# A change to a kernel

A Trainium2 kernel in Tile for eight cores. Each change is traced through the code before it is run; then its result is given, and at the end why.

## The inputs

From the reference program:

~~~python
D_MODEL = 1024
BATCH = 1
SEQ = 512
DEPTH = 2
CTX_LEN = 256
GRID_W = 64
MIX_WIDTH = D_MODEL
GLA_HEADS = 4
GLA_DV = MIX_WIDTH // 2 // GLA_HEADS
GLA_DK = GLA_DV // 2
GLA_RANK = 16
GLA_TAU = 16.0
GLA_CHUNK = 64
GLA_K_W = GLA_HEADS * GLA_DK
GLA_V_W = GLA_HEADS * GLA_DV
FOURIER_GROUPS = 4
FOURIER_WIDTH = MIX_WIDTH // 4
CONV_GROUPS = 4
CONV_WIDTH = MIX_WIDTH - GLA_V_W - FOURIER_WIDTH
CONV_K = 3
FFN_HIDDEN = -(-8 * D_MODEL // (3 * 256)) * 256
RMS_EPS = 1e-6
N_MOD = 6
STATE_COLS = GLA_K_W + GLA_V_W + 2 * GLA_RANK
IN_COLS = STATE_COLS + GLA_K_W + GLA_V_W + FOURIER_WIDTH + 3 * CONV_WIDTH
STATE_SPLITS = [GLA_K_W, GLA_K_W + GLA_V_W, GLA_K_W + GLA_V_W + GLA_RANK]
kernel_name = "hybrid_gla_fourier_conv_dit_block"
_drawn_inputs = setup_float32
def setup_float32(seed: int = 0) -> dict:
    key = jax.random.key(0)
    ks = jax.random.split(key, 24)
    f32 = jnp.float32
    D = D_MODEL
    def nrm(k, shape, scale):
        return jax.random.normal(k, shape, f32) * scale
    def gain(k, shape):
        return 1.0 + 0.05 * jax.random.normal(k, shape, f32)
    return {
        "x": nrm(ks[0], (BATCH, SEQ, D), 1.0),
        "c": nrm(ks[1], (BATCH, D), 1.0),
        "ctx": nrm(ks[2], (BATCH, CTX_LEN, D), 1.0),
        "c_ctx": nrm(ks[3], (D,), 1.0),
        "w_mod": nrm(ks[4], (DEPTH, D, N_MOD * D), 0.5 * D ** -0.5),
        "b_mod": nrm(ks[5], (DEPTH, N_MOD * D), 0.02),
        "g_mix_pre": gain(ks[6], (DEPTH, D)),
        "g_mix_post": gain(ks[7], (DEPTH, D)),
        "g_ffn_pre": gain(ks[8], (DEPTH, D)),
        "g_ffn_post": gain(ks[9], (DEPTH, D)),
        "w_in": nrm(ks[10], (DEPTH, D, IN_COLS), D ** -0.5),
        "w_dec_f": nrm(ks[11], (DEPTH, GLA_RANK, GLA_K_W), GLA_RANK ** -0.5),
        "b_dec_f": nrm(ks[12], (DEPTH, GLA_K_W), 0.1),
        "w_dec_b": nrm(ks[13], (DEPTH, GLA_RANK, GLA_K_W), GLA_RANK ** -0.5),
        "b_dec_b": nrm(ks[14], (DEPTH, GLA_K_W), 0.1),
        "gla_norm_w": gain(ks[15], (DEPTH, GLA_V_W)),
        "conv_w": nrm(ks[16], (DEPTH, CONV_K, CONV_WIDTH), CONV_K ** -0.5),
        "conv_b": nrm(ks[17], (DEPTH, CONV_WIDTH), 0.02),
        "w_out": nrm(ks[18], (DEPTH, MIX_WIDTH, D), MIX_WIDTH ** -0.5),
        "w_ffn_in": nrm(ks[19], (DEPTH, D, 2 * FFN_HIDDEN), D ** -0.5),
        "w_ffn_out": nrm(ks[20], (DEPTH, FFN_HIDDEN, D), FFN_HIDDEN ** -0.5),
    }
def setup_float32(seed=0):
    import zlib
    import numpy as np
    out = dict(_drawn_inputs(seed))
    spreads = {}
    factors = {'ctx': 2.79,
     'c_ctx': 4.06,
     'g_mix_post': 3.214,
     'g_ffn_post': 3.18,
     'b_dec_f': 4.914,
     'b_dec_b': 4.862,
     'gla_norm_w': 5.357,
     'conv_b': 8.0}
    for name, (base, spread) in spreads.items():
        noise = np.random.default_rng([zlib.crc32(name.encode()), seed]).standard_normal(out[name].shape)
        drawn = base * np.exp(spread * noise) if base else spread * noise
        out[name] = __import__('jax').numpy.asarray(drawn.astype(out[name].dtype))
    for name, factor in factors.items():
        out[name] = (out[name] * factor).astype(out[name].dtype)
    return out
def setup_inputs():
    return {k: jnp.asarray(v).astype(jnp.bfloat16) for k, v in setup_float32(0).items()}
~~~

## The kernel

This version passes the check below. Parts that the changes do not touch are left out, as marked.

~~~python
import math
from contextlib import nullcontext
import numpy as np
import ml_dtypes
import concourse.bass as bass
from concourse import mybir
from concourse.kernels.custom_comms.mesh import tile_mesh_einops_device
DT = mybir.dt
BF = DT.bfloat16
F32 = DT.float32
AF = mybir.ActivationFunctionType
OP = mybir.AluOpType
GROUPS = [list(range(8))]
ALL = ("core_a", "core_b", "hbm")
HEAD = ("core_a", "core_b")
EPS = 1e-6
KT = 8
NS = 22
def input_shard_spec():
    return {
        "x": (None, ALL, None),
        "ctx": (None, ALL, None),
        "w_dec_f": (None, None, HEAD),
        "b_dec_f": (None, HEAD),
        "w_dec_b": (None, None, HEAD),
        "b_dec_b": (None, HEAD),
        "conv_w": (None, None, ALL),
        "conv_b": (None, ALL),
    }
# ... lines 30 to 70 left out
def _dft512():
    n = np.arange(512)
    ang = 2 * np.pi * ((n[:, None] * n[None, :]) % 512) / 512
    t = np.stack([np.cos(ang), np.sin(ang)])
    t = t.reshape(2, 4, 128, 512).transpose(2, 0, 1, 3).reshape(128, 4096)
    return t.astype(ml_dtypes.bfloat16)
def _pos():
    n, dim, gw = 512, 1024, 64
    row = np.repeat(np.arange(n // gw), gw).astype(np.float32)
    col = np.tile(np.arange(gw), n // gw).astype(np.float32)
    q = dim // 4
    fr = (1.0 / (10000.0 ** (np.arange(q, dtype=np.float32) / q))).astype(np.float32)
    def enc(v):
        a = (v[:, None] * fr[None, :]).astype(np.float32)
        return np.concatenate([np.sin(a), np.cos(a)], -1)
    pe = np.concatenate([enc(row), enc(col)], -1).astype(np.float32)
    return np.ascontiguousarray(pe.reshape(8, 64, 8, 128).transpose(0, 3, 2, 1)).reshape(8, 128, 512)
def kernel(tc, ins, outs):
    nc = tc.nc
# ... lines 90 to 94 left out
    V, S, T, G = nc.vector, nc.scalar, nc.tensor, nc.gpsimd
    def dma(o, i):
        nc.sync.dma_start(out=o, in_=i)
    with tc.sbuf_pool(name="sb", bufs=1) as sb, tc.sbuf_pool(name="wk", bufs=1) as wk, tc.psum_pool(
        name="ps", bufs=8
    ) as psp:
        def ps(shape, dtype=F32):
            return psp.tile(shape, dtype, name="pst", tag="ps")
        NCST = cst_np.shape[1]
        NC0 = coff["mid_f"][0]
        cst = sb.tile([128, NCST], BF, name="cst")
        dma(cst[:, 0:NC0], cst_d[:, 0:NC0])
        def C(nm):
            o, w = coff[nm]
            return cst[:, o : o + w]
        pid = nc.sync.partition_id()
        wm1 = [sb.tile([128, KT, 256], BF, name="wm1", tag="wm1"), None]
        wm2 = [sb.tile([128, KT, 512], BF, name="wm2", tag="wm2"), None]
        sent = []
        def coll(o, i, **kw):
            with tc.issue_after(sent[-1]) if sent else nullcontext():
                tile_mesh_einops_device(tc, o, i, replica_groups=GROUPS, stream=f"s{len(sent) % 8}", **kw)
            sent.append(
                next(
                    i
                    for i in reversed(nc.cur_bb.bb.instructions)
                    if isinstance(i, mybir.InstRemoteDMABroadcastHostgenTriggerAnt)
                )
            )
        hist, gates = [], []
        def after(d, i, why):
            tc.add_manual_dep(
                d.ins,
                i.ins.name,
                mybir.DependencyInfo(mybir.DependencyClass.Sync, mybir.DependencyReason.DATA),
                reason=why,
            )
        def gate(i):
            gates.append(i)
        def tdma(o, i, depth=3):
            d = nc.sync.dma_start(out=o, in_=i)
            if len(hist) >= depth:
                after(d, hist[-depth], "bound the weight loads in flight")
            while gates:
                after(d, gates.pop(), "keep the weight loads behind the exchanges")
            tc.keep_in_program_order(d)
            hist.append(d)
        def small(o, i):
            tc.keep_in_program_order(nc.sync.dma_start(out=o, in_=i))
        def load_mod1(l):
            for h in range(2):
                tdma(
                    wm1[l][:, 4 * h : 4 * h + 4, :],
                    ins["w_mod"][l, 512 * h : 512 * h + 512, bass.ds(pid * 256, 256)].rearrange(
                        "(k p) c -> p k c", p=128
                    ),
                )
        def load_mod2(l):
            for h in range(4):
                tdma(
                    wm2[l][:, 2 * h : 2 * h + 2, :],
                    ins["w_mod"][l, 256 * h : 256 * h + 256, bass.ds(2048 + pid * 512, 512)].rearrange(
                        "(k p) c -> p k c", p=128
                    ),
                )
        rows2 = sb.tile([16, 128], BF, name="rows2")
        rowsb = sb.tile([96, 128], BF, name="rowsb")
        nc.scalar.dma_start(out=rows2[0:8, :], in_=ins["c"][0, :].rearrange("(k p) -> k p", p=128))
        nc.scalar.dma_start(out=rows2[8:16, :], in_=ins["c_ctx"][:].rearrange("(k p) -> k p", p=128))
        G.dma_start(out=rowsb[:, :], in_=ins["b_mod"][:, :].rearrange("l (q p) -> (l q) p", p=128))
        load_mod1(0)
        xt = sb.tile([96, 1024], BF, name="xt", tag="xt")
# ... lines 167 to 169 left out
        pos = wk.tile([128, KT, 64], F32, name="pos", tag="big_x", bufs=2)
        dma(pos[:], pos_d[bass.ds(pid, 1), :, :].rearrange("o p (k t) -> (o p) k t", k=KT))
        rows = sb.tile([64, 128], BF, name="rows")
        rowsc = sb.tile([8, 32], BF, name="rowsc")
        gnw = sb.tile([128, 2, 4], BF, name="gnw")
        def load_small():
            for n, nm in enumerate(("g_mix_pre", "g_mix_post", "g_ffn_pre", "g_ffn_post")):
                G.dma_start(out=rows[16 * n : 16 * n + 16, :], in_=ins[nm][:, :].rearrange("l (k p) -> (l k) p", p=128))
        def load_conv():
            for l in range(2):
                small(rowsc[4 * l : 4 * l + 3, :], ins["conv_w"][l, :, :])
                small(rowsc[4 * l + 3 : 4 * l + 4, :], ins["conv_b"][l : l + 1, :])
        load_small()
        wA = [sb.tile([128, KT, 160], BF, name=f"wA{l}") for l in range(2)]
        wQ = [sb.tile([128, KT, 64], BF, name=f"wQ{l}") for l in range(2)]
        wC = [sb.tile([128, KT, 128], BF, name=f"wC{l}") for l in range(2)]
        wRt = sb.tile([128, KT, 512], BF, name="wR")
        wR = [wRt, wRt]
        wKQ = [sb.tile([128, 2, KT, 2, 64], BF, name=f"wKQ{l}") for l in range(2)]
        wOt = sb.tile([128, KT, 1024], BF, name="wO", tag="wO")
        wO = [wOt, wOt]
        wFt = sb.tile([128, KT, 704], BF, name="wF")
        wF = [wFt, wFt]
        w2t = sb.tile([128, NS, 1024], BF, name="w2")
        w2 = [w2t, w2t]
        wdec = [sb.tile([33, 128], BF, name=f"wdec{l}") for l in range(2)]
        for l in range(2):
            V.memset(wdec[l][0:32, :], 0.0)
        dft = sb.tile([128, 2, 4, 512], BF, name="dft")
        def load_in(l):
            w = ins["w_in"]
            hd = pid // 2
            def src(o, n):
                return w[l, :, bass.ds(o, n)].rearrange("(k p) c -> p k c", p=128)
            tdma(wC[l][:, :, 32:64], w[l, :, 768:800].rearrange("(k p) c -> p k c", p=128), 5)
            small(wdec[l][0:16, 0:64], ins["w_dec_f"][l, :, :])
            small(wdec[l][16:32, 64:128], ins["w_dec_b"][l, :, :])
            small(wdec[l][32:33, 0:64], ins["b_dec_f"][l : l + 1, :])
            small(wdec[l][32:33, 64:128], ins["b_dec_b"][l : l + 1, :])
            tdma(wC[l][:, :, 0:32], src(1824 + pid * 32, 32), 5)
            tdma(wC[l][:, :, 64:96], src(2080 + pid * 32, 32), 5)
            tdma(wC[l][:, :, 96:128], src(2336 + pid * 32, 32), 5)
            tdma(wA[l][:, :, 0:64], src(256 + pid * 64, 64), 5)
            tdma(wA[l][:, :, 64:128], src(hd * 64, 64), 5)
            tdma(wA[l][:, :, 128:160], src(1568 + pid * 32, 32), 5)
            tdma(wQ[l][:, :, :], src(800 + hd * 64, 64), 5)
        def dup_kq(l):
            for d in range(2):
                V.tensor_copy(wKQ[l][:, 0, :, d, :], wA[l][:, :, 64:128])
                V.tensor_copy(wKQ[l][:, 1, :, d, :], wQ[l][:, :, :])
        def load_r(l):
            for hh in range(4):
                tdma(
                    wR[l][:, 2 * hh : 2 * hh + 2, :],
                    ins["w_in"][l, 256 * hh : 256 * hh + 256, 1056:1568].rearrange("(k p) c -> p k c", p=128),
                )
        def load_dft(part):
            dd = dft_d[:, :].rearrange("p (a k n) -> p a k n", a=2, k=4)
            for a in (part,):
                for h in range(2):
                    tdma(dft[:, a, 2 * h : 2 * h + 2, :], dd[:, a, 2 * h : 2 * h + 2, :])
        def load_out(l):
            w = ins["w_out"]
            for h in range(2):
                hs = slice(512 * h, 512 * h + 512)
                tdma(wO[l][:, 6:8, hs], w[l, 768:1024, hs].rearrange("(q a) n -> q a n", a=2))
                tdma(wO[l][:, 4:6, hs], w[l, 512:768, hs].rearrange("(j p) n -> p j n", p=128))
            g = w[l, 0:512, :].rearrange("(q a) n -> q a n", a=4)
            for a in range(4):
                tdma(wO[l][:, a, :], g[:, a, :])
        FB = ((0, 128), (128, 128), (256, 96))
        def load_ffn(l):
            w = ins["w_ffn_in"]
            for k in range(0, KT, 4):
                for h in range(2):
                    tdma(
                        wF[l][:, k : k + 4, 352 * h : 352 * h + 352],
                        w[l, 128 * k : 128 * k + 512, bass.ds(2816 * h + pid * 352, 352)].rearrange(
                            "(k p) c -> p k c", p=128
                        ),
                    )
        def load_ffn2(l, js):
            w = ins["w_ffn_out"][l, :, :].rearrange("(R f) n -> R f n", R=8)
            for j in js:
                i, a = j // 8, j % 8
                b, n = FB[i]
                sv = w[:, b : b + n, :].rearrange("R (p a) n -> R p a n", p=16)
                tdma(w2[l][:, j, :], sv[:, :, a, :])
        load_in(0)
        NC1 = coff["dftc"][0]
        tdma(cst[:, NC0:NC1], cst_d[:, NC0:NC1])
        ident = C("ident")
        rp2 = ps([128, 16], BF)
        T.transpose(rp2[:], rows2[:], ident[0:16, 0:16])
        par2 = sb.tile([128, 16], F32, name="par2")
        V.tensor_copy(par2[:], rp2[:])
        bmod = sb.tile([128, 96], F32, name="bmod")
        e0 = sb.tile([128, 16], F32, name="e0")
        S.activation(e0[:], par2[:], AF.Tanh, scale=0.5)
        V.tensor_scalar(e0[:], e0[:], 0.5, 0.5, OP.mult, OP.add)
        sc = sb.tile([128, 2, KT], BF, name="sc")
        V.tensor_mul(sc[:].rearrange("p a k -> p (a k)"), e0[:], par2[:])
        par = sb.tile([128, 64], F32, name="par")
        cpar = sb.tile([32, 8], F32, name="cpar")
        def gain_params():
            rb = ps([128, 96], BF)
            T.transpose(rb[:], rowsb[:], ident[0:96, 0:96])
            V.tensor_copy(bmod[:], rb[:])
            rp = ps([128, 64], BF)
            T.transpose(rp[:], rows[0:64, :], ident[0:64, 0:64])
            V.tensor_copy(par[:], rp[:])
        def conv_params():
            rp = ps([32, 8], BF)
            T.transpose(rp[:], rowsc[:, :], ident[0:8, 0:8])
            V.tensor_copy(cpar[:], rp[:])
        res = sb.tile([128, KT, 96], F32, name="res")
        Hs = sb.tile([128, NS, 96], BF, name="Hs")
        hJ = sb.tile([128, KT, 96], BF, name="h")
        streams = {}
        for nm, tl, lo in (("c", 32, 0), ("x", 64, 32)):
            st = dict(nm=nm, tl=tl, lo=lo, T=8 * tl, nt=tl // 16, nch=tl // 8, si=1 if nm == "c" else 0)
            streams[nm] = st
            st["lra"] = sb.tile([33, 8 * tl], BF, name=f"lra_{nm}")
            ns = st["nch"] + (1 if nm == "c" else 0)
            st["ns"] = ns
            st["vblk"] = sb.tile([128, st["nt"], 128], BF, name=f"vblk_{nm}")
            st["d0"] = sb.tile([128, 64, ns], F32, name=f"d0_{nm}")
            st["h"] = hJ[:, :, lo : lo + tl]
        Yc = sb.tile([128, 2, 96], BF, name="Yc")
        Yf = sb.tile([128, 4, 96], BF, name="Yf")
        Yo = sb.tile([128, 4, 96], BF, name="Yo")
        sr = sb.tile([128, 4, 96], BF, name="sr")
        zero = sb.tile([128, 64], BF, name="zero")
# ... lines 303 to 308 left out
        modt = [sb.tile([128, 48, 2], F32, name=f"modt{l}") for l in range(2)]
        def mod_part(l, parts, later=False):
# ... lines 311 to 326 left out
            def send():
                ml = sb.tile([128, nt_ * 2], F32, name=f"ml{l}{parts[0]}")
                V.tensor_copy(ml[:], mp[:].rearrange("p q c -> p (q c)"))
                mg = sb.tile([128, 8, nt_ * 2], F32, name=f"mg{l}{parts[0]}")
                coll(mg[:], ml[:], repeat="R p f -> S p R f")
                return lambda: add(mg)
            def add(mg):
                q0 = 0
                for p, nq in zip(parts, nqs):
                    r0, nr = 16 * p, 8 * nq
                    V.tensor_tensor(
                        modt[l][:, r0 : r0 + nr, :].rearrange("p (R q) c -> p R q c", R=8),
                        mg[:, :, 2 * q0 : 2 * (q0 + nq)].rearrange("p R (q c) -> p R q c", c=2),
                        bmod[:, 48 * l + r0 : 48 * l + r0 + nr]
                        .rearrange("p (R q) -> p R q", R=8)
                        .unsqueeze(3)
                        .to_broadcast([128, 8, nq, 2]),
                        OP.add,
                    )
                    q0 += nq
            return send if later else send()
        def coefs(l, sub, what):
            m = modt[l]
            b = 24 * sub
            for si in (1, 0):
                if what == "pre":
                    A = sb.tile([128, KT], F32, name=f"cA{l}{si}{sub}")
# ... lines 354 to 357 left out
                else:
                    Gt = sb.tile([128, KT], F32, name=f"cG{l}{si}{sub}")
# ... lines 360 to 362 left out
        def over_t(ap, ks, tl):
            a = ap[:, ks]
            return a.unsqueeze(2).to_broadcast([128, a.shape[1], tl])
        def over_k(ap, ks):
            return ap.unsqueeze(1).to_broadcast([128, ks.stop - ks.start, ap.shape[1]])
        def halves(g):
            return (slice(0, 8),) if g["nm"] == "c" else (slice(0, 4), slice(4, 8))
        def big(g, nm):
            t = "c" if g["nm"] == "c" else "x"
            return wk.tile([128, KT, g["tl"]], BF, name=f"{nm}_{g['nm']}", tag=f"norm_{t}", bufs=2)
        def rsqrt(out, m, tl, nm):
            s = math.sqrt(0.375)
            y = wk.tile([128, tl], DT.int32, name=f"ry_{nm}")
            V.tensor_scalar(y[:], m.bitcast(DT.int32), -0.5, 1597463007.0, OP.mult, OP.add)
            yf = y[:].bitcast(F32)
            t = wk.tile([128, tl], F32, name=f"rt_{nm}")
            V.tensor_tensor(t[:], m, yf, OP.mult)
            V.scalar_tensor_tensor(t[:], t[:], s, yf, OP.mult, OP.mult)
            V.scalar_tensor_tensor(t[:], t[:], -1.25 / s, t[:], OP.add, OP.mult)
            V.scalar_tensor_tensor(out, t[:], 1.875, yf, OP.add, OP.mult)
        def rstd(sp, g, nm="rstd"):
            tl = g["tl"]
            r = wk.tile([128, tl], BF, name=f"{nm}_{g['nm']}")
            if lnexp[0]:
                t = wk.tile([128, tl], F32, name=f"ln_{g['nm']}")
                S.activation(t[:], sp[:], AF.Ln)
                S.activation(r[:], t[:], AF.Exp, scale=-0.5)
            else:
                rsqrt(r[:], sp[:], tl, g["nm"])
            return r
        def ln_exp(on):
            lnexp[0] = on
            if on:
                S.preload_act_table_set("natural_log_exp_and_others")
        def mean_sq(g, srcs):
            tl = g["tl"]
            sp = ps([128, tl])
            T.matmul(sp[:], C("eps")[0:2, :], C("one")[0:2, 0:tl], start=True, stop=False)
            sq = wk.tile([128, KT, tl], BF, name=f"sq_{g['nm']}", tag="sq_c" if g["nm"] == "c" else "sq_x")
            k0 = 0
            for src, n in srcs:
                S.activation(sq[:, k0 : k0 + n, :], src, AF.Square)
                for k in range(k0, k0 + n):
                    T.matmul(sp[:], C("ones"), sq[:, k, :], start=False, stop=(k == KT - 1))
                k0 += n
            return sp
        def cols(g, st):
            return slice(st["lo"] - g["lo"], st["lo"] - g["lo"] + st["tl"])
        def resv(g, ks=slice(0, 8)):
            return res[:, ks, g["lo"] : g["lo"] + g["tl"]]
        def post(g, l, sub, ysrc, last=None):
            ys = big(g, "ys")
            n = KT // len(ysrc)
            for i, y in enumerate(ysrc):
                ks = slice(n * i, n * i + n)
                for st in g["parts"]:
                    cs = cols(g, st)
                    V.tensor_tensor(
                        ys[:, ks, cs], y[:, :, cs], over_t(coef[l][st["si"], sub, "G"], ks, st["tl"]), OP.mult
                    )
            sp = mean_sq(g, [(y[:], n) for y in ysrc])
            yield
            r = rstd(sp, g)
            for ks in halves(g):
                V.tensor_tensor(ys[:, ks, :], ys[:, ks, :], over_k(r[:], ks), OP.mult)
                V.tensor_tensor(
                    resv(g, ks) if last is None else last[:, ks, :], resv(g, ks), ys[:, ks, :], OP.add
                )
            yield
        def pre_stats(g):
            return mean_sq(g, [(resv(g, ks), ks.stop - ks.start) for ks in halves(g)])
        def send_h(st, q, ks):
            hi = st["h"][:, ks, :]
            coll(
                st["H"][:, ks, :, :], hi, repeat="R p k t -> S p k R t")
        def pre(g, l, sub):
            sp = pre_stats(g)
            xs = big(g, "xs")
            for ks in halves(g):
                for st in g["parts"]:
                    cs = cols(g, st)
                    V.tensor_tensor(
                        xs[:, ks, cs], res[:, ks, st["lo"] : st["lo"] + st["tl"]],
                        over_t(coef[l][st["si"], sub, "A"], ks, st["tl"]), OP.mult,
                    )
            yield
            r = rstd(sp, g)
            for st in g["parts"]:
                cs = cols(g, st)
                st["H"] = sb.tile([128, KT, 8, st["tl"]], BF, name=f"H_{st['nm']}")
                for q, ks in enumerate(halves(st)):
                    V.tensor_tensor(xs[:, ks, cs], xs[:, ks, cs], over_k(r[:, cs], ks), OP.mult)
                    st["hi"] = V.tensor_tensor(
                        st["h"][:, ks, :], xs[:, ks, cs], over_t(coef[l][st["si"], sub, "B"], ks, st["tl"]), OP.add
                    )
                    send_h(st, q, ks)
            yield
        def mixer(st, l, state_only, started=None):
            nm, tl, Tn, nt, nch, ns = st["nm"], st["tl"], st["T"], st["nt"], st["nch"], st["ns"]
            H = st["H"]
            rpt = 128 // tl
            vblk = st["vblk"]
            def hk(k):
                return H[:, k, :, :]
            vt = wk.tile([128, nt, 64], BF, name=f"vt_{nm}")
            ut = wk.tile([128, nt, 32], BF, name=f"ut_{nm}")
            wid = 128 if state_only else 160
            c0, c1 = (32, 64) if state_only else (0, 128)
            t3 = ps([c1 - c0, Tn])
            for k in range(KT):
                i = T.matmul(t3[:], wC[l][:, k, c0:c1], hk(k), start=(k == 0), stop=(k == KT - 1))
                if k == 0 and started:
                    started(i)
            V.tensor_copy(st["lra"][0:32, :], t3[32 - c0 : 64 - c0, :])
            tps = []
            def tok(m):
                if m % 2 == 0:
                    tps.append(ps([128, 2, wid]))
                for k in range(KT):
                    T.matmul(
                        tps[-1][:, m % 2, :],
                        H[:, k, rpt * m : rpt * m + rpt, :].rearrange("p R t -> p (R t)"),
                        wA[l][:, k, 0:wid],
                        start=(k == 0),
                        stop=(k == KT - 1),
                    )
            tok(0)
            gp = ps([128, nt, 128])
            for m in range(nt):
                T.matmul(gp[:, m, :], st["lra"][:, 128 * m : 128 * m + 128], wdec[l][:], start=True, stop=True)
            lg = wk.tile([128, nt, 128], BF, name=f"lg_{nm}")
            S.activation(lg[:], gp[:], AF.Softplus, scale=-1.0)
            for m in range(1, nt):
                tok(m)
# ... lines 497 to 506 left out
                o = nch - 2 - 2 * m
                T.matmul(gl[64:128, o : o + 2], lg[:, m, 64:128], C("ind_b"), start=True, stop=True)
            e4 = wk.tile([128, nt, 2, 64], BF, name=f"e4_{nm}")
            S.activation(e4[:].rearrange("p m d c -> p m (d c)"), ul[:], AF.Exp)
            S.activation(
                st["d0"][:, :, 1:ns], gl[:, 0 : ns - 1].unsqueeze(1).to_broadcast([128, 64, ns - 1]), AF.Exp
            )
            for j, tp in enumerate(tps):
                sl = slice(2 * j, 2 * j + 2)
                V.tensor_copy(vblk[0:64, sl, 0:64], tp[0:64, :, 0:64])
                V.tensor_copy(vblk[64:128, sl, 64:128], tp[64:128, :, 0:64])
            for j, tp in enumerate(tps):
                sl = slice(2 * j, 2 * j + 2)
                V.tensor_tensor(
                    e4[:, sl], e4[:, sl], tp[:, :, 64:128].unsqueeze(2).to_broadcast([128, 2, 2, 64]), OP.mult
                )
            def proj(wi, scl):
                p_ = ps([128, Tn])
                for k in range(KT):
                    T.matmul(
                        p_[:],
                        wKQ[l][:, wi, k, :, :].rearrange("p d c -> p (d c)"),
                        hk(k),
                        start=(k == 0),
                        stop=(k == KT - 1),
                    )
                s_ = wk.tile([128, Tn], BF, name=f"kq{wi}_{nm}")
                S.activation(s_[:], p_[:], AF.Copy, scale=scl)
                return s_
            es = []
            def gexp(nmm, scales):
                gm = ps([128, Tn])
                for m in range(nt):
                    for d, dn in enumerate("fb"):
                        T.matmul(
                            gm[64 * d : 64 * d + 64, 128 * m : 128 * m + 128],
                            lg[:, m, 64 * d : 64 * d + 64],
                            C(f"{nmm}_{dn}"),
                            start=True,
                            stop=True,
                        )
                for sc_ in scales:
                    e = wk.tile([128, Tn], BF, name=f"ex{len(es)}_{nm}")
                    S.activation(e[:], gm[:], AF.Exp, scale=sc_)
                    es.append(e)
            if not state_only:
                P1 = sb.tile([128, 8, tl], BF, name=f"P1_{nm}")
                P2 = sb.tile([32, 8, tl], BF, name=f"P2_{nm}")
                P1f = P1[:].rearrange("p S t -> p (S t)")
                t3s = wk.tile([128, Tn], BF, name=f"t3s_{nm}")
                S.activation(t3s[:], t3[:], AF.Copy)
                for j, tp in enumerate(tps):
                    sl = slice(2 * j, 2 * j + 2)
                    S.activation(vt[:, sl, :], tp[:, :, 0:64], AF.Copy)
                    V.tensor_copy(ut[:, sl, :], tp[:, :, 128:160])
                ks = proj(0, 1.0)
                gexp("mid", (1.0, -1.0))
                z = wk.tile([32, Tn], BF, name=f"z_{nm}")
                ac = wk.tile([32, Tn], BF, name=f"ac_{nm}")
                cw = 4 * l
                V.tensor_tensor(z[:], t3s[64:96, :], t3s[96:128, :], OP.mult)
                V.tensor_scalar(ac[:], z[:], cpar[:, cw + 1 : cw + 2], cpar[:, cw + 3 : cw + 4], OP.mult, OP.add)
            yield
            ds = ps([128, 64, ns])
            init = c["sfin"] if nm == "x" else zero[:]
            T.matmul(ds[:, :, 0], C("ident"), init, start=True, stop=True)
            for n in range(nch):
                m, p0 = n // 2, 64 * (n % 2)
                for d in range(2):
                    sl = (n if d == 0 else nch - 1 - n) + 1
                    if sl < ns:
                        T.matmul(
                            ds[64 * d : 64 * d + 64, :, sl],
                            e4[:, m, d, :],
                            vblk[:, m, p0 : p0 + 64],
                            start=True,
                            stop=True,
                        )
            Sd = wk.tile([128, 64, ns], BF, name=f"S_{nm}")
            V.tensor_tensor_scan(
# ... lines 587 to 589 left out
                0.0,
                OP.mult,
                OP.add,
            )
            if nm == "c":
                st["sfin"] = Sd[:, :, ns - 1]
            if state_only:
                yield
                return
            qs = proj(1, 0.125)
            gexp("cum", (1.0,))
            qp, kn, qg = es
            V.tensor_tensor(kn[:], kn[:], ks[:], OP.mult)
            def a2a(dst, src, a, nmp):
                coll(
                dst, src, rearrange="R (p a) S t -> S (R p) a t", sizes={"a": a})
            own = slice(st["lo"], st["lo"] + tl)
            V.scalar_tensor_tensor(
                ac[:, 1:Tn], z[:, 0 : Tn - 1], cpar[:, cw : cw + 1], ac[:, 1:Tn], OP.mult, OP.add
            )
            V.scalar_tensor_tensor(
                ac[:, 0 : Tn - 1], z[:, 1:Tn], cpar[:, cw + 2 : cw + 3], ac[:, 0 : Tn - 1], OP.mult, OP.add
            )
            V.tensor_tensor(P2[:].rearrange("p S t -> p (S t)"), ac[:], t3s[0:32, :], OP.mult)
            a2a(Yc[:, :, own], P2[:], 2, "p3")
            V.tensor_tensor(qp[:], qp[:], qs[:], OP.mult)
            V.tensor_tensor(qg[:], qg[:], qs[:], OP.mult)
            yield
            Ps = []
            for d, dn in enumerate("fb"):
                sp = ps([128, nt, 128])
                for m in range(nt):
                    cs = slice(128 * m, 128 * m + 128)
# ... lines 623 to 629 left out
                P_ = wk.tile([128, nt, 128], BF, name=f"P{d}_{nm}")
                V.tensor_tensor(P_[:], sp[:], C(f"msk_{dn}").unsqueeze(1).to_broadcast([128, nt, 128]), OP.mult)
                Ps.append(P_)
            fo = ps([128, Tn])
            nf = 1 if nm == "x" else 2
            for a in range(2):
                for m in range(nt):
                    T.matmul(
                        fo[64 + 32 * a : 96 + 32 * a, :],
                        ut[:, m, :],
                        dft[:, a, m, 0 : 512 : nf],
                        start=(m == 0),
                        stop=(m == nt - 1),
                    )
            S.activation(P1f[64:128, :], fo[64:128, :], AF.Copy, scale=1.0 / math.sqrt(Tn * 64))
            a2a(Yf[:, :, own], P1[64:128, :, :], 4, "p0")
            yield
            op_, ob_ = ps([64, Tn]), ps([64, Tn])
            for n in range(nch):
                c2 = slice(64 * n, 64 * n + 64)
                T.matmul(ob_[:, c2], Sd[64:128, :, nch - 1 - n], qg[64:128, c2], start=True, stop=True)
            obs = wk.tile([64, Tn], F32, name=f"obs_{nm}", tag="big_c" if nm == "c" else "big_x", bufs=2)
            S.activation(obs[:], ob_[:], AF.Copy)
            for m in range(nt):
                cs = slice(128 * m, 128 * m + 128)
                T.matmul(op_[:, cs], vt[:, m, :], Ps[0][:, m, :], start=True, stop=False)
                T.matmul(op_[:, cs], vt[:, m, :], Ps[1][:, m, :], start=False, stop=False)
                for q in range(2):
                    n = 2 * m + q
                    c2 = slice(64 * n, 64 * n + 64)
                    T.matmul(op_[:, c2], Sd[0:64, :, n], qg[0:64, c2], start=False, stop=(q == 1))
            st["last"] = V.tensor_tensor(P1f[0:64, :], op_[:], obs[:], OP.add)
            a2a(Yo[:, :, own], P1[0:64, :, :], 4, "p2")
            yield
        def gate_r(g, l):
            nm, tl = g["nm"], g["tl"]
            own = slice(g["lo"], g["lo"] + tl)
            rp_ = ps([128, 4, tl])
            for a in range(4):
                for k in range(KT):
                    T.matmul(
                        rp_[:, a, :],
                        wR[l][:, k, a : 512 : 4],
                        hJ[:, k, own],
                        start=(k == 0),
                        stop=(k == KT - 1),
                    )
            gw = gnw[:, l, :].unsqueeze(2).to_broadcast([128, 4, tl])
            sg = wk.tile([128, 4, 96], BF, name="sg")[:, :, own]
            e = wk.tile([128, 4, 96], F32, name="re")[:, :, own]
            S.activation(e, rp_[:], AF.Exp, scale=-1.0)
            S.activation(e, e, AF.Ln, bias=1.0)
            S.activation(sg, e, AF.Exp, scale=-1.0)
            V.tensor_tensor(sr[:, :, own], rp_[:], gw, OP.mult)
            V.tensor_tensor(sr[:, :, own], sr[:, :, own], sg, OP.mult)
        class Acc:
            def __init__(self, g, nslot, w, rhs):
                self.g, self.n, self.w, self.rhs, self.seen = g, nslot, w, rhs, 0
                self.ys = [ps([128, ks.stop - ks.start, g["tl"]]) for ks in halves(g)]
            def add(self, part):
                for ks, y in zip(halves(self.g), self.ys):
                    for o in range(ks.start, ks.stop):
                        for n, k in enumerate(part):
                            T.matmul(
                                y[:, o - ks.start, :],
                                self.w[:, k, 128 * o : 128 * o + 128],
                                self.rhs(k),
                                start=(self.seen + n == 0 and o == ks.start),
                                stop=(self.seen + n == self.n - 1 and o == ks.stop - 1),
                            )
                self.seen += len(part)
        def mix_out(g, l, ysrc):
            nm, tl = g["nm"], g["tl"]
            own = slice(g["lo"], g["lo"] + tl)
            fp = ps([128, 2, tl])
            for j in range(2):
                for a in range(4):
                    T.matmul(
                        fp[:, j, :],
                        C("dftc")[:, 256 * a + 128 * j : 256 * a + 128 * j + 128],
                        Yf[:, a, own],
                        start=(a == 0),
                        stop=(a == 3),
                    )
            yf = wk.tile([128, 2, tl], BF, name=f"yf_{nm}")
            V.tensor_copy(yf[:], fp[:])
            yield
            yg = wk.tile([128, 4, 96], BF, name="yg")[:, :, 0:tl]
            def rhs(k):
                return yg[:, k, :] if k < 4 else yf[:, k - 4, :] if k < 6 else Yc[:, k - 6, own]
            acc = Acc(g, 8, wO[l], rhs)
            ysrc[:] = acc.ys
            acc.add([6, 7])
            sq = wk.tile([128, 4, 96], BF, name="osq")[:, :, 0:tl]
            S.activation(sq, Yo[:, :, own], AF.Square)
            sp = ps([128, tl])
            T.matmul(sp[:], C("eps")[0:2, :], C("one")[0:2, 0:tl], start=True, stop=False)
            for a in range(4):
                T.matmul(sp[:], C("blk32"), sq[:, a, :], start=False, stop=(a == 3))
            acc.add([4, 5])
            V.tensor_tensor(yg, Yo[:, :, own], sr[:, :, own], OP.mult)
            yield
            r = rstd(sp, g, "orstd")
            V.tensor_tensor(yg, yg, r[:].unsqueeze(1).to_broadcast([128, 4, tl]), OP.mult)
            acc.add([0, 1, 2, 3])
            yield
        def ffn_in(st, l, started=None):
            nm, tl, Tn = st["nm"], st["tl"], st["T"]
            H = st["H"]
            for i, M in enumerate((128, 128, 96)):
                if nm == "c":
                    both = ps([M, 2, Tn])
                    pa, pu = both[:, 0, :], both[:, 1, :]
                else:
                    pa, pu = ps([M, Tn])[:], ps([M, Tn])[:]
                for p_, base in ((pa, 0), (pu, 352)):
                    for k in range(KT):
                        mmi = T.matmul(
                            p_,
                            wF[l][:, k, base + 128 * i : base + 128 * i + M],
                            H[:, k, :, :],
# ... lines 751 to 756 left out
                e = wk.tile([M, Tn], F32, name=f"fe_{nm}", tag=f"big_{nm}", bufs=2)
                S.activation(e[:], pa, AF.Tanh, scale=0.5)
                V.scalar_tensor_tensor(e[:], e[:], 1.0, pa, OP.add, OP.mult)
                hp = sb.tile([M, 8, tl], BF, name=f"hp{i}_{nm}")
                V.scalar_tensor_tensor(
                    hp[:].rearrange("p S t -> p (S t)"), pu, 0.5, e[:], OP.mult, OP.mult
                )
                coll(
# ... lines 765 to 767 left out
        def ffn_acc(g, l):
            return Acc(g, NS, w2[l], lambda k: Hs[:, k, g["lo"] : g["lo"] + g["tl"]])
        HP = [list(range(8)), list(range(8, 16)), list(range(16, 22))]
        def warm(n):
            w = ps([128, 512])
            for _ in range(n):
                T.matmul(w[:], ident, dft[:, 0, 0, :], start=True, stop=True)
        def run():
# ... lines 776 to 779 left out
            with tc.issue_after(sent[-1]):
                for st in (c, x):
                    G.memset(st["lra"][32:33, :], 1.0)
                    G.memset(st["vblk"][:], 0.0)
                    G.memset(st["d0"][:], 0.0)
                G.memset(zero[:], 0.0)
# ... lines 786 to 791 left out
            for g, sp in ((gC, spc), (gX, spx)):
                r = rstd(sp, g)
                xs[g["nm"]] = big(g, "xs")
                for ks in halves(g):
                    V.tensor_tensor(xs[g["nm"]][:, ks, :], resv(g, ks), over_k(r[:], ks), OP.mult)
            S.preload_act_table_set("softplus")
            gain_params()
            add0()
            coefs(0, 0, "pre")
            for st in (c, x):
                st["H"] = sb.tile([128, KT, 8, st["tl"]], BF, name=f"H_{st['nm']}")
                xt_ = xs[st["nm"]]
                for q, ks in enumerate(halves(st)):
                    for op, wh, o in ((OP.mult, "A", xt_), (OP.add, "B", st["h"])):
                        hi = V.tensor_tensor(
                            o[:, ks, :], xt_[:, ks, :], over_t(coef[0][st["si"], 0, wh], ks, st["tl"]), op
# ... lines 808 to 811 left out
            load_mod2(0)
            load_conv()
            for l in range(2):
                small(gnw[:, l, :], ins["gla_norm_w"][l, :].rearrange("(q a) -> q a", a=4))
            load_dft(0)
            load_dft(1)
            tdma(cst[:, NC1:NCST], cst_d[:, NC1:NCST])
            load_r(0)
            load_out(0)
            dup_kq(0)
            def loads_x(i):
                load_ffn(0)
            mc, mx = mixer(c, 0, False), mixer(x, 0, False, loads_x)
            next(mc)
            next(mx)
            S.preload_act_table_set("exp_and_others")
            add1 = mod_part(0, [1])
            conv_params()
            next(mc)
# ... lines 831 to 843 left out
            wm1[1] = sb.tile([128, KT, 256], BF, name="wm1", tag="wm1")
            load_mod1(1)
            wm2[1] = sb.tile([128, KT, 512], BF, name="wm2", tag="wm2")
# ... lines 847 to 880 left out
            for p in HP:
                acc.add(p)
            pj = post(gJ, 0, 1, acc.ys)
            next(pj)
# ... lines 885 to 888 left out
            next(qj)
            gate_r(gX, 1)
            S.preload_act_table_set("softplus")
            def loads_1(i):
                gate(i)
                load_out(1)
                load_ffn(1)
                load_ffn2(1, range(3))
            mc, mx = mixer(c, 1, True), mixer(x, 1, False, loads_1)
            dup_kq(1)
            next(mc)
            next(mx)
            S.preload_act_table_set("exp_and_others")
            next(mc)
            next(mc)
            for _ in range(4):
                next(mx)
            gate(x["last"])
            load_ffn2(1, range(3, 11))
# ... lines 908 to 927 left out
            for p in HP:
                acc.add(p)
            xb = sb.tile([128, KT, 64], BF, name="xb")
            px = post(gX, 1, 1, acc.ys, xb)
            next(px)
            next(px)
            xo = sb.tile([64, 1024], BF, name="xo", tag="xt")
            og = sb.tile([64, 2, 8, 512], BF, name="og", tag="wO")
            for q in range(2):
                cs = slice(512 * q, 512 * q + 512)
                tp = ps([64, 512], BF)
                for k in range(4):
                    T.transpose(tp[:, 128 * k : 128 * k + 128], xb[:, 4 * q + k, :], ident)
                S.activation(xo[:, cs], tp[:], AF.Copy)
                coll(
                og[:, q], xo[:, cs], repeat="R t f -> S t R f")
                dma(out[0, :, cs].rearrange("(R t) f -> t R f", t=64), og[:, q])
        ET = mybir.EngineType
# ... lines 946 to 948 left out
~~~

## The check

Each version is built for the chip and then run in the instruction-level simulator with its race detector on. The run must end, and the outputs must be finite and agree with the reference within bounds. A version can fail by a data race, a semaphore race, a deadlock, NaN or inf, wrong values, a read of memory that it has not written, or a refusal by the build. The simulator fills memory that was never written with NaN and refuses most reads of bytes that still belong to an earlier tile. Tile gives a tile its slot at its first write; tiles of one tag take their slots in the order in which the code first writes them, while other ready work may be reordered; a deadlock over slots is found when the kernel is built.

## Change 1, to the kernel above

~~~diff
--- before.py
+++ after.py
@@ -180,12 +180,10 @@
                 small(rowsc[4 * l : 4 * l + 3, :], ins["conv_w"][l, :, :])
                 small(rowsc[4 * l + 3 : 4 * l + 4, :], ins["conv_b"][l : l + 1, :])
         load_small()
-        wA = [sb.tile([128, KT, 160], BF, name=f"wA{l}") for l in range(2)]
-        wQ = [sb.tile([128, KT, 64], BF, name=f"wQ{l}") for l in range(2)]
+        wA = [sb.tile([128, KT, 224], BF, name=f"wA{l}") for l in range(2)]
         wC = [sb.tile([128, KT, 128], BF, name=f"wC{l}") for l in range(2)]
         wRt = sb.tile([128, KT, 512], BF, name="wR")
         wR = [wRt, wRt]
-        wKQ = [sb.tile([128, 2, KT, 2, 64], BF, name=f"wKQ{l}") for l in range(2)]
         wOt = sb.tile([128, KT, 1024], BF, name="wO", tag="wO")
         wO = [wOt, wOt]
         wFt = sb.tile([128, KT, 704], BF, name="wF")
@@ -209,14 +207,10 @@
             tdma(wC[l][:, :, 0:32], src(1824 + pid * 32, 32), 5)
             tdma(wC[l][:, :, 64:96], src(2080 + pid * 32, 32), 5)
             tdma(wC[l][:, :, 96:128], src(2336 + pid * 32, 32), 5)
-            tdma(wA[l][:, :, 0:64], src(256 + pid * 64, 64), 5)
-            tdma(wA[l][:, :, 64:128], src(hd * 64, 64), 5)
-            tdma(wA[l][:, :, 128:160], src(1568 + pid * 32, 32), 5)
-            tdma(wQ[l][:, :, :], src(800 + hd * 64, 64), 5)
-        def dup_kq(l):
-            for d in range(2):
-                V.tensor_copy(wKQ[l][:, 0, :, d, :], wA[l][:, :, 64:128])
-                V.tensor_copy(wKQ[l][:, 1, :, d, :], wQ[l][:, :, :])
+            tdma(wA[l][:, :, 32:96], src(256 + pid * 64, 64), 5)
+            tdma(wA[l][:, :, 96:160], src(hd * 64, 64), 5)
+            tdma(wA[l][:, :, 0:32], src(1568 + pid * 32, 32), 5)
+            tdma(wA[l][:, :, 160:224], src(800 + hd * 64, 64), 5)
         def load_r(l):
             for hh in range(4):
                 tdma(
@@ -467,6 +461,7 @@
             vt = wk.tile([128, nt, 64], BF, name=f"vt_{nm}")
             ut = wk.tile([128, nt, 32], BF, name=f"ut_{nm}")
             wid = 128 if state_only else 160
+            v0 = wid - 128
             c0, c1 = (32, 64) if state_only else (0, 128)
             t3 = ps([c1 - c0, Tn])
             for k in range(KT):
@@ -482,7 +477,7 @@
                     T.matmul(
                         tps[-1][:, m % 2, :],
                         H[:, k, rpt * m : rpt * m + rpt, :].rearrange("p R t -> p (R t)"),
-                        wA[l][:, k, 0:wid],
+                        wA[l][:, k, 32 - v0 : 160],
                         start=(k == 0),
                         stop=(k == KT - 1),
                     )
@@ -513,26 +508,23 @@
             )
             for j, tp in enumerate(tps):
                 sl = slice(2 * j, 2 * j + 2)
-                V.tensor_copy(vblk[0:64, sl, 0:64], tp[0:64, :, 0:64])
-                V.tensor_copy(vblk[64:128, sl, 64:128], tp[64:128, :, 0:64])
+                V.tensor_copy(vblk[0:64, sl, 0:64], tp[0:64, :, v0 : v0 + 64])
+                V.tensor_copy(vblk[64:128, sl, 64:128], tp[64:128, :, v0 : v0 + 64])
             for j, tp in enumerate(tps):
                 sl = slice(2 * j, 2 * j + 2)
                 V.tensor_tensor(
-                    e4[:, sl], e4[:, sl], tp[:, :, 64:128].unsqueeze(2).to_broadcast([128, 2, 2, 64]), OP.mult
+                    e4[:, sl], e4[:, sl], tp[:, :, v0 + 64 : v0 + 128].unsqueeze(2).to_broadcast([128, 2, 2, 64]), OP.mult
                 )
-            def proj(wi, scl):
+            def proj():
                 p_ = ps([128, Tn])
                 for k in range(KT):
-                    T.matmul(
-                        p_[:],
-                        wKQ[l][:, wi, k, :, :].rearrange("p d c -> p (d c)"),
-                        hk(k),
-                        start=(k == 0),
-                        stop=(k == KT - 1),
-                    )
-                s_ = wk.tile([128, Tn], BF, name=f"kq{wi}_{nm}")
-                S.activation(s_[:], p_[:], AF.Copy, scale=scl)
-                return s_
+                    T.matmul(p_[:], wA[l][:, k, 96:224], hk(k), start=(k == 0), stop=(k == KT - 1))
+                kq = [wk.tile([128, Tn], BF, name=f"kq{i}_{nm}") for i in range(2)]
+                for d in range(2):
+                    S.activation(kq[0][64 * d : 64 * d + 64, :], p_[0:64, :], AF.Copy)
+                for d in range(2):
+                    V.tensor_scalar_mul(kq[1][64 * d : 64 * d + 64, :], p_[64:128, :], 0.125)
+                return kq
             es = []
             def gexp(nmm, scales):
                 gm = ps([128, Tn])
@@ -557,15 +549,15 @@
                 S.activation(t3s[:], t3[:], AF.Copy)
                 for j, tp in enumerate(tps):
                     sl = slice(2 * j, 2 * j + 2)
-                    S.activation(vt[:, sl, :], tp[:, :, 0:64], AF.Copy)
-                    V.tensor_copy(ut[:, sl, :], tp[:, :, 128:160])
-                ks = proj(0, 1.0)
+                    S.activation(vt[:, sl, :], tp[:, :, v0 : v0 + 64], AF.Copy)
+                    V.tensor_copy(ut[:, sl, :], tp[:, :, 0:32])
+                ks, qs = proj()
                 gexp("mid", (1.0, -1.0))
                 z = wk.tile([32, Tn], BF, name=f"z_{nm}")
                 ac = wk.tile([32, Tn], BF, name=f"ac_{nm}")
                 cw = 4 * l
                 V.tensor_tensor(z[:], t3s[64:96, :], t3s[96:128, :], OP.mult)
-                V.tensor_scalar(ac[:], z[:], cpar[:, cw + 1 : cw + 2], cpar[:, cw + 3 : cw + 4], OP.mult, OP.add)
+                G.tensor_scalar(ac[:], z[:], cpar[:, cw + 1 : cw + 2], cpar[:, cw + 3 : cw + 4], OP.mult, OP.add)
             yield
             ds = ps([128, 64, ns])
             init = c["sfin"] if nm == "x" else zero[:]
@@ -596,7 +588,6 @@
             if state_only:
                 yield
                 return
-            qs = proj(1, 0.125)
             gexp("cum", (1.0,))
             qp, kn, qg = es
             V.tensor_tensor(kn[:], kn[:], ks[:], OP.mult)
@@ -604,13 +595,13 @@
                 coll(
                 dst, src, rearrange="R (p a) S t -> S (R p) a t", sizes={"a": a})
             own = slice(st["lo"], st["lo"] + tl)
-            V.scalar_tensor_tensor(
+            G.scalar_tensor_tensor(
                 ac[:, 1:Tn], z[:, 0 : Tn - 1], cpar[:, cw : cw + 1], ac[:, 1:Tn], OP.mult, OP.add
             )
-            V.scalar_tensor_tensor(
+            G.scalar_tensor_tensor(
                 ac[:, 0 : Tn - 1], z[:, 1:Tn], cpar[:, cw + 2 : cw + 3], ac[:, 0 : Tn - 1], OP.mult, OP.add
             )
-            V.tensor_tensor(P2[:].rearrange("p S t -> p (S t)"), ac[:], t3s[0:32, :], OP.mult)
+            G.tensor_tensor(P2[:].rearrange("p S t -> p (S t)"), ac[:], t3s[0:32, :], OP.mult)
             a2a(Yc[:, :, own], P2[:], 2, "p3")
             V.tensor_tensor(qp[:], qp[:], qs[:], OP.mult)
             V.tensor_tensor(qg[:], qg[:], qs[:], OP.mult)
@@ -713,6 +704,8 @@
                     )
             yf = wk.tile([128, 2, tl], BF, name=f"yf_{nm}")
             V.tensor_copy(yf[:], fp[:])
+            sq = wk.tile([128, 4, 96], BF, name="osq")[:, :, 0:tl]
+            S.activation(sq, Yo[:, :, own], AF.Square)
             yield
             yg = wk.tile([128, 4, 96], BF, name="yg")[:, :, 0:tl]
             def rhs(k):
@@ -720,8 +713,6 @@
             acc = Acc(g, 8, wO[l], rhs)
             ysrc[:] = acc.ys
             acc.add([6, 7])
-            sq = wk.tile([128, 4, 96], BF, name="osq")[:, :, 0:tl]
-            S.activation(sq, Yo[:, :, own], AF.Square)
             sp = ps([128, tl])
             T.matmul(sp[:], C("eps")[0:2, :], C("one")[0:2, 0:tl], start=True, stop=False)
             for a in range(4):
@@ -818,7 +809,6 @@
             tdma(cst[:, NC1:NCST], cst_d[:, NC1:NCST])
             load_r(0)
             load_out(0)
-            dup_kq(0)
             def loads_x(i):
                 load_ffn(0)
             mc, mx = mixer(c, 0, False), mixer(x, 0, False, loads_x)
@@ -895,7 +885,6 @@
                 load_ffn(1)
                 load_ffn2(1, range(3))
             mc, mx = mixer(c, 1, True), mixer(x, 1, False, loads_1)
-            dup_kq(1)
             next(mc)
             next(mx)
             S.preload_act_table_set("exp_and_others")
~~~

### Trace

1. The hunks, in order.
 a. `wA` goes from [128, 8, 160] to [128, 8, 224]; `wQ` and `wKQ` go.
 b. `load_in`: columns become u 0:32, v 32:96, k 96:160, q 160:224. `dup_kq` goes.
 c. `mixer`: `v0 = wid - 128`; the moving operand becomes `wA[l][:, k, 32 - v0 : 160]`.
 d. `vblk` and `e4` read `tp` at offset `v0`.
 e. `proj` makes k and q from one PSUM bank, with four copies into `kq0_*` and `kq1_*`.
 f. `vt` and `ut` offsets; `ks, qs = proj()`; the `ac` start moves to GpSimd.
 g. The later `qs = proj(1, 0.125)` goes.
 h. Two `scalar_tensor_tensor` and the `P2` product move to GpSimd.
 i. `mix_out`: the `osq` square moves before the first yield.
 j. Both `dup_kq` calls go.

2. Space. `wQ` was 2·8·64·2 = 2048 bytes a partition and `wKQ` 2·2·8·2·64·2 = 8192. `wA` grows by 2·8·64·2 = 2048. The net is 8192 bytes less, so there is no room problem.

3. Do the four loads cover `wA` with the right weights? Their widths are 32 (source 1568, Fourier), 64 (256 + pid·64, v), 64 (hd·64, k) and 64 (800 + hd·64, q). They tile 0:224 with no gap or overlap. Each source offset is paired with the same quantity as before. The number of `tdma` calls stays eight, so `hist[-5]` counts as before.

4. Token products. Full mixer: wid 160, v0 32, slice 0:160 gives 160 columns: u at 0:32, v at 32:96, k at 96:160. `tp[:, :, v0 : v0 + 64]` is v, `v0 + 64 : v0 + 128` is 96:160, k, and `ut` takes 0:32. State only: wid 128, v0 0, slice 32:160 gives 128 columns, v at 0:64 and k at 64:128. For x, nt = 4: m = 0 and 1 fill `tps[0]`, m = 2 and 3 fill `tps[1]`, each 2·160·4 = 1280 bytes, inside a bank. For c, nt = 2 and one tile serves. All offsets agree.

5. `proj`. The stationary slice 96:224 is 128 contiguous columns: output rows 0:64 are k, 64:128 are q. The old stationary held k twice, giving k in both halves. The new copies put `p_[0:64]` at rows 0:64 and 64:128 of `kq[0]`, and `p_[64:128]` times 0.125 in both halves of `kq[1]`. The loops d = 0, 1 cover all 128 rows, so nothing unwritten is read by `kn*ks`, `qp*qs` or `qg*qs`. The factor 0.125 is a power of two, so bf16 rounding is unaffected. Tn = 512 makes `p_` exactly 2048 bytes, one bank.

6. Are the copies legal when input and output start at different partitions? Each operand starts at 0 or 64 with 64 rows. ScalarE and VectorE may read PSUM, and the output is bf16 in SBUF, so the 4-byte PSUM write rule is not engaged. The kernel already copies `t3[32:64]` to `lra[0:32]` on VectorE, a shift of the same kind, but that alone proves nothing for ScalarE; the Trainium skill states an operand as a start address and one channel count, which leaves the two starts independent.

7. Can ScalarE and VectorE collide in `p_`'s bank? ScalarE reads partitions 0:64 and VectorE 64:128. The Trainium skill on PSUM says different 32-partition quadrants of one bank may be accessed together and were measured clean. Tile also orders same-bank pairs within one tensor. No conflict.

8. Slots. `kq0_x` and `kq1_x` have separate names, each made once per full mixer. In layer 1, `kq1_x` is written a stage earlier than before, yet its layer 0 readers (`qp`, `qg`) belong to a mixer long finished in code order. In PSUM, one `ps` tile fewer is taken per full mixer, and `p_` needs only local copies to be freed. No new cycle appears.

9. GpSimd operands: `ac`, `z`, `cpar`, `t3s` and `P2` are all SBUF, partitions 0:32; none is PSUM, so the ban on PSUM for that engine is respected. The scalars are float32 [32, 1]. For x, `ac` is set on 0:512, then 1:512 accumulates `z[0:511]`, then 0:511 accumulates `z[1:512]`. Output and `in1` of each are the same elements, so in-place use reads each before writing it. Each Q7 core keeps to its own 16 partitions, and Tile's semaphores order the V, S and G accesses.

10. Is `cpar` written before `ac` reads it? The printed text puts `conv_params()` after the first `next` on each mixer, while `ac` precedes the first printed yield. The state-only mixer is advanced three times (`next(mc)` thrice) and prints only two yields; the x mixer is advanced five times and prints four. One yield must therefore lie in left-out lines 497 to 506, and the `ac` line falls in the second stage, after `conv_params()`. The read follows the write, and changing its engine leaves that dependence in place.

11. Could GpSimd's queue now block an exchange forever? `P2`'s product waits on `ac` and `t3s`, which depend on earlier exchanges only; its own send follows it. `issue_after` chains sends in code order. Every core runs the same order, so waits point backwards and no cycle forms.

12. `osq` earlier: who writes `Yo` before stage one of `mix_out`? `a2a(Yo...)` is in the mixer's fifth stage. In layer 1, `next(mx)` plus four more reach it before line 908, so the later hidden `mix_out` call reads finished data. In layer 0 the calls lie in left-out lines of `run`, so their exact place is not shown; `Yf`, read in the same stage, comes from the fourth stage only, so the printed text leaves this order open. `osq` keeps its single slot and only reader, the `blk32` matmul.

13. Removed blocks: `dup_kq` carried only copies into `wKQ`; the one printed reader, old `proj`, now reads `wA` directly, and Tile orders that matmul after the two DMAs covering 96:224.

14. No fault is found on the printed lines. The riskiest access is the early square of `Yo`; layer 1 is closed by `for _ in range(4): next(mx)`, with layer 0 a remaining uncertainty. Next is the partition-shifted copy in `proj`, closed by its full row cover. The forecast is a pass.

Verdict before the run: it passes the check (chance of passing: 86 in 100).

### Result

The version was refused by the build.

~~~text
ValueError: I-545: Engine Pool is invalid for TensorScalarPtr instruction. Must be DVE. A scalar_tensor_tensor runs only on the Vector engine (DVE), and the compiler refuses the program. Use nc.vector.scalar_tensor_tensor
~~~

## Trying a fix

The message names engine Pool and instruction TensorScalarPtr, says that it must run on DVE, and ties the refusal to `scalar_tensor_tensor`. Two printed lines issue that operation on GpSimd: the `G.scalar_tensor_tensor` calls in `mixer`, one accumulating into `ac[:, 1:Tn]` from `z[:, 0 : Tn - 1]`, the other into `ac[:, 0 : Tn - 1]` from `z[:, 1:Tn]`. The change turned both from `V` to `G`. Step 9 tested their memory and partitions, but not whether the engine accepts the operation. A repair can put both back on VectorE. The other moved operations stay on GpSimd: `G.tensor_scalar`, which starts `ac`, and `G.tensor_tensor`, which makes `P2`. The message's explanation names neither, and the start of `ac` is traced earlier than both refused calls. Every other printed `scalar_tensor_tensor` is already on `V`.

~~~diff
--- before.py
+++ after.py
@@ -596,8 +596,8 @@
                 dst, src, rearrange="R (p a) S t -> S (R p) a t", sizes={"a": a})
             own = slice(st["lo"], st["lo"] + tl)
-            G.scalar_tensor_tensor(
+            V.scalar_tensor_tensor(
                 ac[:, 1:Tn], z[:, 0 : Tn - 1], cpar[:, cw : cw + 1], ac[:, 1:Tn], OP.mult, OP.add
             )
-            G.scalar_tensor_tensor(
+            V.scalar_tensor_tensor(
                 ac[:, 0 : Tn - 1], z[:, 1:Tn], cpar[:, cw + 2 : cw + 3], ac[:, 0 : Tn - 1], OP.mult, OP.add
             )
~~~

Both calls return to the engine that the message demands, with the operands of the passing kernel. `ac` now goes from GpSimd to VectorE and `P2` back to GpSimd; Tile tracks both handovers, and no tile or byte is added. A second fault may still show: the build may refuse `G.tensor_scalar` with its two `cpar` operands, or the early read of `Yo` may matter in layer 0, where lines are left out. A pass is likelier. Chance of passing: 77 in 100.

The patched version passed the check.

The run confirms that the build accepts the program once both calls are on `V`, and that its outputs pass; it was not run on a chip. The patch cures the fault for the check. It gives up part of the change: the two outer-tap accumulations of the convolution stay off GpSimd. The `G.tensor_scalar` start of `ac` and the `P2` product stay there and were accepted. No run tested the other hunks alone.

## Why change 1 failed

The rule that decides the case is one of the build: a `scalar_tensor_tensor` runs only on the Vector engine. The build's own text gives it without a condition on the operands, and it holds for both moved accumulations alike. Before the change these lines were protected because they went through `V`, which the kernel sets to `nc.vector`, as do all its other printed calls of that operation.

On a chip. The build refuses this version, so no program exists and nothing reaches a chip.

The trace in hindsight. Step 9 went wrong. It opened with "GpSimd operands" and checked memory, partitions, scalar shape and in-place use, then closed the move. Only operands were tested, never the instruction itself. The diff printed `G.scalar_tensor_tensor` twice, and every such call printed in the kernel before the change was on `V`: in `rsqrt`, `ffn_in` and the convolution. That pattern did not prove a ban, but it marked the operation as one to test against the builder's engine rule.

Step 12 left the layer 0 order of the early square open; the patched version carries it too and passed, so it did not fail there. In step 3 the load count is right: eight `tdma` calls before and after. Step 14 inherited the miss of step 9: its "No fault is found on the printed lines" is false, and the square of `Yo` and the shifted copies that it ranked as the risks are both in the patched version.

To carry over. When a change moves an instruction to another engine, check that this operation is accepted on that engine as well as its operands; `scalar_tensor_tensor` is refused on GpSimd, while `tensor_scalar` and `tensor_tensor` were accepted there in the patched version.
